# A change to a kernel

A Trainium2 kernel in Tile. Each change is traced through the code before it is run; then its result is given, and at the end why.

## The inputs

From the reference program:

~~~python
D_MODEL = 2048
BATCH = 1
SEQ = 256
DEPTH = 1
HEAD_DIM = 128
ATTN_Q_HEADS = 16
ATTN_KV_HEADS = 4
ATTN_GROUP = ATTN_Q_HEADS // ATTN_KV_HEADS
IDX_HEADS = 16
IDX_DIM = 64
TOPK_MAX = 256
Q_BLOCK = 128
RET_HEADS = 8
RET_QK_DIM = 128
RET_V_DIM = 256
RET_CHUNK = 128
ROPE_BASE = 10000.0
D_FF = 4 * D_MODEL
EPS = 1e-6
ATTN_W = ATTN_Q_HEADS * HEAD_DIM
KV_W = ATTN_KV_HEADS * HEAD_DIM
IDX_Q_W = IDX_HEADS * IDX_DIM
RET_QK_W = RET_HEADS * RET_QK_DIM
RET_V_W = RET_HEADS * RET_V_DIM
IN_SPLITS = (ATTN_W, KV_W, KV_W, IDX_Q_W, IDX_DIM, IDX_HEADS,
             RET_QK_W, RET_QK_W, RET_V_W, RET_V_W, D_MODEL, D_MODEL)
D_IN = ATTN_W + 2 * KV_W + IDX_Q_W + IDX_DIM + IDX_HEADS + 2 * RET_QK_W + 2 * RET_V_W + 2 * D_MODEL
kernel_name = "hybrid_dsa_retention_gated_block"
_drawn_inputs = setup_inputs
def setup_inputs(seed: int = 0) -> dict:
    key = jax.random.key(seed)
    ks = jax.random.split(key, 14)
    def w(k, shape, fan_in):
        return jax.random.normal(k, shape, jnp.float32) * fan_in ** -0.5
    def gain(k, shape):
        return 1.0 + 0.02 * jax.random.normal(k, shape, jnp.float32)
    return {
        "x": jax.random.normal(ks[0], (BATCH, SEQ, D_MODEL), jnp.float32),
        "ln1_g": gain(ks[1], (DEPTH, D_MODEL)),
        "w_in": w(ks[2], (DEPTH, D_MODEL, D_IN), D_MODEL),
        "q_norm_g": gain(ks[3], (DEPTH, HEAD_DIM)),
        "k_norm_g": gain(ks[4], (DEPTH, HEAD_DIM)),
        "ret_gn_g": gain(ks[5], (DEPTH, RET_V_W)),
        "ret_gn_b": 0.02 * jax.random.normal(ks[6], (DEPTH, RET_V_W), jnp.float32),
        "w_up_attn": w(ks[7], (DEPTH, ATTN_W, D_MODEL), ATTN_W),
        "w_up_ret": w(ks[8], (DEPTH, RET_V_W, D_MODEL), RET_V_W),
        "w_out": w(ks[9], (DEPTH, D_MODEL, D_MODEL), D_MODEL),
        "ln2_g": gain(ks[10], (DEPTH, D_MODEL)),
        "w_ff1": w(ks[11], (DEPTH, D_MODEL, D_FF), D_MODEL),
        "w_ff2": w(ks[12], (DEPTH, D_FF, D_MODEL), D_FF),
    }
def setup_inputs(seed=0):
    import zlib
    import numpy as np
    out = dict(_drawn_inputs(seed))
    spreads = {}
    factors = {'ln1_g': 2.672,
     'q_norm_g': 8.0,
     'k_norm_g': 8.0,
     'ret_gn_g': 8.0,
     'ret_gn_b': 8.0,
     'ln2_g': 9.87}
    for name, (base, spread) in spreads.items():
        noise = np.random.default_rng([zlib.crc32(name.encode()), seed]).standard_normal(out[name].shape)
        drawn = base * np.exp(spread * noise) if base else spread * noise
        out[name] = __import__('jax').numpy.asarray(drawn.astype(out[name].dtype))
    for name, factor in factors.items():
        out[name] = (out[name] * factor).astype(out[name].dtype)
    return out
~~~

## The kernel

This version passes the check below. Parts that the changes do not touch are left out, as marked.

~~~python
import math
from contextlib import ExitStack, nullcontext
import numpy as np
import concourse.bass as bass
import concourse.tile as tile
from concourse import mybir
from concourse._compat import with_exitstack
F32 = mybir.dt.float32
F32R = mybir.dt.float32r
I32 = mybir.dt.int32
U16 = mybir.dt.uint16
AF = mybir.ActivationFunctionType
ALU = mybir.AluOpType
AX = mybir.AxisListType
P = 128
D = 2048
S = 256
T = S // P
DK = D // P
BN = 512
HD = 128
NKV = 4
GRP = 4
IH = 16
ID = 64
RH = 8
RD = 128
RV = 256
DFF = 4 * D
KC, HC = 4, 2
FG = 8
NG = DFF // (FG * P)
TOPK = min(256, S // 4)
EPS = 1e-6
BIG = 1e30
GONE = -3e38
OFF_AQ, OFF_AK, OFF_AV, OFF_IQ = 0, 2048, 2560, 3072
OFF_RQ, OFF_RK, OFF_RV, OFF_RG, OFF_GA, OFF_GB = 4176, 5200, 6224, 8272, 10320, 12368
IN = 368
IW = 3 * IN
C_ID = 0
C_CM = 128
C_DEC = 256
C_END = 2304
# ... lines 45 to 65 left out
    return c, tab.reshape(P, -1)
def stream():
    b = []
    def cols(key, off, n):
        b.extend(((key, i), "w_in", 0, DK, off + i * BN, BN) for i in range(n))
    cols("AK", OFF_AK, 1)
    b += [(("I", i), "w_in", 0, DK, OFF_IQ + i * IN, IN) for i in range(3)]
    cols("AV", OFF_AV, 1)
    cols("AQ", OFF_AQ, 4)
    cols("RQ", OFF_RQ, 2)
    cols("RK", OFF_RK, 2)
    for key, off in (("GA", OFF_GA), ("GB", OFF_GB)):
        for u in range(2):
            for q, (k0, i) in QUARTERS.items():
                b += [((q, (key, u), h), "w_in", k0 + h * KC, KC, off + (2 * u + i) * BN, BN) for h in range(HK // KC)]
    b += [(("UA", i), "w_up_attn", 0, DK, i * BN, BN) for i in range(4)]
    cols("RG", OFF_RG, 4)
    cols("RV", OFF_RV, 4)
    b += [(("UR", i), "w_up_ret", 0, DK, i * BN, BN) for i in range(4)]
    b += [(("O", i), "w_out", 0, DK, i * BN, BN) for i in range(4)]
    b += [(("F1", i), "w_ff1", 0, DK, i * BN, BN) for i in (1, 0)]
    for g in range(1, NG):
        for q, (k0, i) in QUARTERS.items():
            b += [((q, g, h), "w_ff1", k0 + h * KC, KC, g * FG * P + i * BN, BN) for h in range(HK // KC)]
    for g in range(NG):
        for i in range(D // BN):
            b += [(("F2", g, i, h), "w_ff2", g * FG + h * KC, KC, i * BN, BN) for h in F2_HALVES]
    return b
HK = DK // 2
QUARTERS = {"A": (0, 0), "B": (0, 1), "C": (HK, 1), "D": (HK, 0)}
X11, X12, X22, G5, G6, G3, G7, X21 = 0, 1, 2, 3, 4, 5, 6, 6
PRODUCTS = ((X11, "A"), (G5, "A"), (G7, "B"), (G3, "C"), (G6, "C"), (X12, "D"), (X22, "D"))
ORDER = (0, 1, 3, 2, 4, 5, 6)
SUMS = {3: ("A", "B", 0), 6: ("A", "B", 1), 9: ("B", "C", 0), 12: ("B", "C", 1),
        15: ("C", "A", 0), 18: ("C", "A", 1), 22: ("D", "C", 0), 25: ("D", "C", 1)}
TIED = {(("GA", 0), ("A", "B", 1)): 4, (("GA", 0), ("B", "C", 0)): 8, (("GA", 1), ("B", "C", 0)): 2, (("GA", 1), ("B", "C", 1)): 4,
        (1, ("A", "B", 1)): 4, (1, ("B", "C", 0)): 4, (1, ("C", "A", 0)): 4}
F2_HALVES = (1, 0)
F2_COLS = [(i, h) for h in F2_HALVES for i in range(2)] + [(i, h) for i in range(2, D // BN) for h in F2_HALVES]
def merged(g):
    f = iter([("F2", g - 1, i, h, s) for i, h in F2_COLS for s in range(KC // HC)])
    out = []
    for n, p in enumerate(ORDER):
        for h in range(HK // KC):
            out += [("Q", g, n, h, s) for s in range(KC // HC)]
            out.append(next(f))
        if p == 4:
            out.append(next(f))
    return out + list(f)
PAIR = (("UR", 0), ("UR", 1))
OPAIR = (("O", 0), ("O", 1))
OTILES = {"A": (OPAIR[0], 0), "B": (OPAIR[1], 0), "C": (OPAIR[1], 1), "D": (OPAIR[0], 1)}
OSUMS = {2: ("A", "B"), 5: ("B", "C"), 8: ("C", "A"), 12: ("D", "C")}
OMIX = [("S", 0, 0), ("S", 0, 1), (OPAIR[0], 2, 0), (OPAIR[0], 2, 1), ("S", 1, 0), ("S", 1, 1), ("S", 2, 0), ("S", 2, 1),
        ("S", 3, 0), ("S", 3, 1), (OPAIR[0], 3, 0), ("S", 4, 0), ("S", 4, 1), (OPAIR[0], 3, 1), ("S", 5, 0), ("S", 5, 1),
        (OPAIR[1], 2, 0), (OPAIR[1], 2, 1), ("S", 6, 0), ("S", 6, 1), (OPAIR[1], 3, 0), (OPAIR[1], 3, 1)]
PARTS = ((0, 1), (2,), (3,))
F1_PARTS = ((1, (0, 1, 2)), (0, (0,)), (1, (3,)), (0, (1, 2, 3)))
BESIDE = {"GA": "UA", "GB": "RG"}
def beside(key, u):
    f = iter([((BESIDE[key], 2 * u + i), h, s) for i in (1, 0) for h in range(DK // KC) for s in range(KC // HC)])
    begin = (key, u) == ("GA", 0)
    out = [next(f) for _ in range(4 if begin else 0)]
    for n, p in enumerate(ORDER):
        for h in range(HK // KC):
            out += [("Q", (key, u), n, h, s) for s in range(KC // HC)]
            if not begin or 2 * n + h not in (0, 10, 13):
                out.append(next(f))
        if p == 4:
            out.append(next(f))
    return out + list(f)
@with_exitstack
def block_kernel(ctx, tc, cst, rot, xt, gains, w, x, ret_gn_g, ret_gn_b, out):
    nc = tc.nc
    x, out = x[0], out[0]
    cp = ctx.enter_context(tc.tile_pool(name="cp", bufs=1))
    wp = ctx.enter_context(tc.tile_pool(name="wp", bufs=1))
    rp = ctx.enter_context(tc.tile_pool(name="rp", bufs=1, side="right"))
    sp = ctx.enter_context(tc.tile_pool(name="sp", bufs=1, side="right"))
    px = ctx.enter_context(tc.tile_pool(name="px", bufs=1, side="right"))
    ap = [ctx.enter_context(tc.tile_pool(name="a0", bufs=1)), tc.alloc_tile_pool(name="a1", bufs=1, reuse_waits="tile")]
    ep = tc.alloc_tile_pool(name="ep", bufs=1, side="right", reuse_waits="tile")
    dp = ctx.enter_context(tc.tile_pool(name="dp", bufs=1, space=bass.MemoryType.DRAM))
    PS = {}
    def banks(**n):
        for pool in reversed(list(PS.values())):
            pool.release()
        PS.clear()
        for name, bufs in n.items():
            PS[name] = tc.alloc_tile_pool(name=name + str(len(uid)), bufs=bufs, space=bass.MemoryType.PSUM, reuse_waits="tile")
        uid.append(0)
    uid = [0]
    ONE = dict(pm=4, pt=2, pa=2)
    TWO = dict(pf=4, pq=3, pt=1)
    THREE = dict(pq=4, pf=4)
    banks(**ONE)
    W_NORM, W_SOFT, W_GN, W_CROSS, W_ROWS, W_LAST, W_QUERY, W_PROBS, W_INDEX = 3, 5, 7, 8, 7, 6, 5, 5, 5
    n_stg, n_mid, n_sm = 8, {"ep": 12, "e4": 20, "e5": 14}, 24
    late = {"ep": ep, "stg": ep}
    n_stage = [0]
    def nm(s):
        uid[0] += 1
        return f"{s}_{uid[0]}"
    def stage(shape=(P, BN)):
        n_stage[0] += 1
        pool, bufs = (late["stg"], 2 if late["stg"] is not late.get("f2") else 4) if n_stage[0] % 4 == 0 and "stg" in late else (sp, n_stg - 2)
        return pool.tile(list(shape), F32, tag="stg", name=nm("stg"), bufs=bufs)
    def mid(shape, dtype=F32):
        return late["ep"].tile(list(shape), dtype, tag="mid", name=nm("mid"), bufs=n_mid[late["ep"].name])
    def small(w):
        return sp.tile([P, w], F32, tag="small", name=nm("small"), bufs=n_sm)
    def psum_t():
        return PS["pt"].tile([P, BN], F32, tag="pt", name=nm("pt"))
    def psum_a():
        return PS["pa"].tile([P, BN], F32, tag="pa", name=nm("pa"))
    def act_pair(slot):
        a = ap[slot].tile([P, DK, 2, S], F32R, tag="act", name=nm("act"))
        return a[:, :, 0, :], a[:, :, 1, :], a
    work = []
    def step():
        for g in list(work):
            if next(g, work) is work:
                work.remove(g)
    def drain():
        while work:
            step()
    gT = cp.tile([P, 2 * DK + 2], F32, name="gT")
    nc.scalar.dma_start(gT, gains)
    g1, g2 = gT[:, 0:DK], gT[:, DK:2 * DK]
    gq, gk = gT[:, 2 * DK:2 * DK + 1], gT[:, 2 * DK + 1:2 * DK + 2]
    xts = px.tile([P, DK, S], F32, tag="big2", name="xts")
    nc.scalar.dma_start(xts[:, :1, :], xt[:, :1, :])
    xsb = [stage() for _ in range(T * 4)]
    csb = cp.tile([P, C_DEC], F32, name="csb")
    ident = csb[:, C_ID:C_ID + P]
    cmk = csb[:, C_CM:C_CM + P]
    warm = cp.tile([P, P], F32, name="warm")
    nc.vector.memset(warm, 0.0)
    wps = psum_a()
    for _ in range(11):
        nc.tensor.matmul(wps[:, :P], warm, warm, start=True, stop=True)
    wout = small(8)
    nc.scalar.activation(wout, warm[:, :8], AF.Copy)
    nc.vector.memset(warm, 1.0)
    at, B, use, off = {}, {}, [], 0
    for key, name, _, nk, _, n in stream():
        B[key] = (nk, n)
        for h in range(nk // KC):
            at[key, h] = (w[off:off + KC * P * n].rearrange("(p c n) -> p c n", p=P, c=KC), n)
            if name != "w_ff2" and key[0] not in QUARTERS and key[0] not in BESIDE.values() and key not in PAIR + OPAIR and key[0] != "F1":
                use += [(z, h, s) for s in range(KC // HC) for z in {("AK", 0): (), ("I", 0): (("AK", 0), key)}.get(key, (key,))]
            off += KC * P * n
        if key == ("RG", 3):
            use += [z for gate in BESIDE for u in range(2) for z in beside(gate, u)]
        if key == PAIR[-1]:
            use += [(z, h, s) for part in PARTS for z in PAIR for h in part for s in range(KC // HC)]
        if key == OPAIR[-1]:
            use += OMIX
        if key == ("F1", 0):
            use += [(("F1", i), h, s) for i, part in F1_PARTS for h in part for s in range(KC // HC)]
    for g in range(1, NG):
        use += merged(g)
    use += [("F2", NG - 1, i, h, s) for i, h in F2_COLS for s in range(KC // HC)]
    def tile_of(item):
        if item[0] == "Q":
            return (PRODUCTS[ORDER[item[2]]][1], item[1], item[3]), 0
        if item[0] == "F2":
            return item[:4], 0
        if item[0] == "S":
            return OTILES[PRODUCTS[ORDER[item[1]]][1]]
        return item[0], item[1]
    def sum_of(item):
        if item[0] == "Q":
            one = SUMS.get(4 * item[2] + 2 * item[3] + item[4])
            if one:
                return [((x, item[1], one[2]), 0) for x in one[:2]]
        if item[0] == "S":
            return [OTILES[x] for x in OSUMS.get(2 * item[1] + item[2], ())]
        return []
    loads, first_use, last_use = [], [], {}
    for i, item in enumerate(use):
        for key in [tile_of(item)] + sum_of(item):
            last_use[key] = i
            if key not in loads[-64:]:
                loads.append(key)
                first_use.append(i)
    one, two = loads.index((("B", ("GA", 0), 1), 0)), loads.index((("UA", 1), 2))
    loads.insert(two, loads.pop(one))
    first_use.insert(two, min(first_use.pop(one), first_use[two]))
    assert one > two and len(loads) == len(set(loads)) == len(at)
    raws, parts, lows = {}, {}, []
    next_load, next_split, now, second_w, n_second = [0], [0], [0], [0], [0]
    quarter, fourth, slots = {}, set(), [-1] * 4
    def ring(key):
        return key[0][0] in BESIDE.values() or (key[0][0] == "F2" and key[0][1] < NG - 1)
    LOAD_AHEAD, SPLIT_AHEAD = 8, 2
    HT = KC // HC
    XROWS = (3, 5, 6, 7)
    def load(i):
        key = loads[i]
        src, n = at[key]
        if ring(key):
            r = raws[key] = late["rawc"][:, second_w[0] % 2]
            second_w[0] += 1
        else:
            j = min(range(4), key=lambda z: slots[z])
            pool, tag, bufs = rp, f"raw{j}", 1
            if key[0][0] in QUARTERS:
                phase = type(key[0][1])
                quarter[phase] = quarter.get(phase, 0) + 1
# ... lines 276 to 279 left out
            r = raws[key] = pool.tile([P, KC, BN], F32, tag=tag, name=nm("raw"), bufs=bufs)
        if i >= 2 * DK // KC:
            nc.sync.dma_start(r[:, :, :n], src)
        elif i % 2:
# ... lines 284 to 295 left out
    def split(i):
        item = use[i]
        key, h = tile_of(item), item[-1]
# ... lines 299 to 304 left out
        pool, bufs = wp, 3
        if i % 4 == 3 and "f1" in late and (late["f1_to"] is None or i < late["f1_to"]):
            pool, bufs = late["f1"], 1
            fourth.add(i)
        hi = pool.tile([P, HC, BN], F32R, tag="whi", name=nm("whi"), bufs=bufs)
        lo = pool.tile([P, HC, BN], F32R, tag="wlo", name=nm("wlo"), bufs=bufs)
# ... lines 311 to 316 left out
    def room(i):
        if ring(loads[i]):
            return second_w[0] - n_second[0] // HT < 2
        return loads[i][0][0] in QUARTERS or min(slots) < next_split[0]
    def depth(i):
        j = i + (3 - i) % 4
        return SPLIT_AHEAD + (j in fourth or (j == i + 3 and "f1" in late and (late["f1_to"] is None or j < late["f1_to"])))
    def ahead(i):
        while True:
            while next_load[0] < len(loads) and first_use[next_load[0]] <= i + LOAD_AHEAD and room(next_load[0]):
                load(next_load[0])
                next_load[0] += 1
            if next_split[0] >= min(len(use), i + depth(i) + 1):
                break
            n_second[0] += ring(tile_of(use[next_split[0]]))
            split(next_split[0])
            next_split[0] += 1
    def weights(what):
        i = now[0]
        assert use[i] == what, (use[i], what)
        now[0] += 1
        ahead(i)
        return parts.pop(i)
    def run_block(key, act, before=None, ps=None, k0=0, k1=None):
        nk, n = B[key]
        ps = ps or [PS["pm"].tile([P, BN], F32, tag="pm", name=nm("pm")) for _ in range(T)]
        for k in range(k0, k1 or nk):
            if k % HC == 0:
                ws = weights((key, k // KC, k % KC // HC))
            if before:
                before(k)
            step()
            products(ps, [p[:, :n] for p in (ws[0][:, k % HC], ws[1][:, k % HC])], [act(k, t) for t in range(T)], k == 0, k == nk - 1)
        return [p[:, :n] for p in ps]
    def products(ps, ws, xs, first, last, skip=False):
        hi, lo = ws
        for p, (h, l) in zip(ps, xs):
            d = p[:, :hi.shape[-1]]
            nc.tensor.matmul(d, h, hi, start=first, stop=False, skip_group_check=skip)
            nc.tensor.matmul(d, h, lo, start=False, stop=False, skip_group_check=skip)
            nc.tensor.matmul(d, l, hi, start=False, stop=last, skip_group_check=skip)
    def of(a):
        return lambda k, t: tuple(z[:, k, t * P:(t + 1) * P] for z in a[:2])
    def rsqrt(v, n, mul):
        a, y, u = small(n), small(n), small(n)
        nc.vector.tensor_scalar(a, v, mul, EPS, op0=ALU.mult, op1=ALU.add)
        nc.vector.tensor_scalar(y.bitcast(I32), a.bitcast(I32), -0.5, float(0x5F3759DF), op0=ALU.mult, op1=ALU.add)
        for _ in range(3):
            nc.vector.tensor_tensor(u, y, y, op=ALU.mult)
            nc.vector.scalar_tensor_tensor(u, u, -0.5, a, op0=ALU.mult, op1=ALU.mult)
            nc.vector.scalar_tensor_tensor(y, u, 1.5, y, op0=ALU.add, op1=ALU.mult)
        return y
    def split_into(act, k0, nk, t, ps):
        src = ps.rearrange("p (c i) -> p c i", c=nk)
        hi = act[0][:, k0:k0 + nk, t * P:(t + 1) * P]
        lo = act[1][:, k0:k0 + nk, t * P:(t + 1) * P]
        nc.scalar.activation(hi, src, AF.Copy)
        nc.vector.tensor_tensor(lo, src, hi.bitcast(F32), op=ALU.subtract)
    def split_pair(dst, src):
        nc.scalar.activation(dst[0], src, AF.Copy)
        nc.vector.tensor_tensor(dst[1], src, dst[0].bitcast(F32), op=ALU.subtract)
    def interleaved(a):
        return a.bitcast(U16).rearrange("p (j h) -> p h j", h=2)
    def planes(a):
        return a.bitcast(U16).rearrange("p (h j) -> p h j", h=2)
    def turned(src, halves, wait, tied=False, dst=None, mirror=None):
# ... lines 383 to 387 left out
        for _ in range(wait):
            yield
        with tc.issue_after(late["split"]):
            if dst is None or len(dst.shape) == 2:
                nc.scalar.activation(interleaved(halves if dst is None else dst), planes(mirror), AF.Copy)
            else:
                nc.scalar.activation(dst.bitcast(U16).rearrange("p c (i h) -> p h c i", h=2), planes(mirror).rearrange("p h (c i) -> p h c i", i=P), AF.Copy)
    def turn_in(act, k0, t, src, tile_for, wait, land=W_CROSS, tied=False, mirror=None):
        for _ in range(wait):
            yield
        halves = tile_for((P, BN))
        yield from turned(src, halves, land, tied, mirror=mirror)
        split_into(act, k0, 4, t, halves)
    hT = act_pair(0)
    ss1 = small(T * 4)
    def prepare(k):
        for c in range(k + 2 if k else 0, min(k + 3, DK)):
            g, src = g1[:, c:c + 1], xts[:, c, :]
            nc.scalar.activation(hT[0][:, c, :], src, AF.Copy, scale=g)
            nc.vector.scalar_tensor_tensor(hT[1][:, c, :], src, g, hT[0][:, c, :].bitcast(F32),
                                           op0=ALU.mult, op1=ALU.subtract)
    def squares(k):
        if k == 6:
            nc.sync.dma_start(csb, cst[:, :C_DEC])
        for i in {8: (0, 1), 10: (2, 3), 11: (4, 5), 13: (6, 7)}.get(k, ()):
            nc.scalar.activation(xsb[i], xsb[i], AF.Square, accum_out=ss1[:, i:i + 1])
    psK, psI = ([PS["pm"].tile([P, BN], F32, tag="pm", name=nm("pm")) for _ in range(T)] for _ in range(2))
    for k in range(0, DK, HC):
        run_block(("AK", 0), of(hT), before=lambda c: (prepare(c), squares(c)), ps=psK, k0=k, k1=k + HC)
        psI = run_block(("I", 0), of(hT), ps=psI, k0=k, k1=k + HC)
    ss = small(T)
    nc.vector.tensor_reduce(ss, ss1.rearrange("p (t i) -> p t i", t=T), axis=AX.X, op=ALU.add)
    r1 = cp.tile([P, T], F32, name="r1")
    nc.vector.tensor_copy(r1, rsqrt(ss, T, 1.0 / D))
    rows = [r1[:, t:t + 1] for t in range(T)]
    rho = cp.tile([P, 1], F32, name="rho")
    nc.vector.reciprocal(rho, rows[0])
    nc.vector.tensor_tensor(rho, rho, rows[1], op=ALU.mult)
    def evict(dst, ps, t, func=AF.Copy):
        nc.scalar.activation(dst, ps, func, scale=rows[t])
    def evicted(ps, t):
        a = stage()
        evict(a, ps, t)
        return a
    def query_scales(ps, r):
        hs = small(4 * T)
        for t in range(T):
            sq = stage()
            nc.scalar.activation(sq, ps[t], AF.Square, scale=rows[t])
            nc.vector.tensor_reduce(hs[:, 4 * t:4 * t + 4], sq.rearrange("p (h d) -> p h d", h=4), axis=AX.X, op=ALU.add)
            yield
        y = rsqrt(hs, 4 * T, 1.0 / HD)
        for t in range(T):
            c = slice(4 * t, 4 * t + 4)
            nc.vector.tensor_scalar(r[:, c], y[:, c], rows[t], HD ** -0.5, op0=ALU.mult, op1=ALU.mult)
# ... lines 443 to 455 left out
    kT = ep.tile([P, NKV, S], F32, tag="kT", name="kT")
    vv = px.tile([P, 2, T, NKV * HD], F32R, tag="big2", name="vv")
    gqk = cp.tile([P, 1], F32, name="gqk")
    nc.vector.tensor_tensor(gqk, gq, gk, op=ALU.mult)
    def key_heads(tiles):
        yield from row_heads(tiles)
        for _ in range(W_NORM):
            yield
        for t, a in enumerate(tiles):
            work.append(key_tile(t, a))
    def key_tile(t, a):
        for _ in range(2 * t):
            yield
        halves = ep.tile([P, BN], F32, tag="halves", name=nm("halves"), bufs=2)
        yield from turned(a, halves, W_CROSS + 2)
        nc.scalar.activation(kT[:, :, t * P:(t + 1) * P], halves.rearrange("p (h i) -> p h i", h=4), AF.Copy, scale=gqk)
    work.append(key_heads([evicted(psK[t], t) for t in range(T)]))
    iqs = ep.tile([P, T, IW], F32, tag="big", name="iqs")
    turned_iq = set()
    def index_tile(t, half):
        for _ in range(t if half else 4 + 2 * t):
            yield
        if "iqT" not in late:
            late["ik2"] = mid([P, T, 2, ID])
            late["iqT"] = ep.tile([P, IH // 2, S], F32, tag="a1", name="iqT")
        c = IH // 4
        dst = late["iqT"][:, half * c:(half + 1) * c, t * P:(t + 1) * P]
        yield from turned(iqs[:, t, half * BN:(half + 1) * BN], stage(), W_INDEX + t if half else W_CROSS, dst=dst)
        turned_iq.add((t, half))
    for i in range(3):
        ps = run_block(("I", i), of(hT)) if i else psI
        for t in range(T):
            evict(iqs[:, t, i * IN:(i + 1) * IN], ps[t], t)
# ... lines 489 to 491 left out
    def indexer():
        ik2, iqT = late["ik2"], late["iqT"]
        iw = cp.tile([P, T, IH], F32, name="iw")
# ... lines 495 to 497 left out
        for _ in range(3):
            yield
        ps = psum_t()
# ... lines 501 to 504 left out
        def logits(t, h0):
            n = (t + 1) * P
            per = BN // n
            banks = [z() for z in (psum_a, psum_t) for _ in range(2)]
            for a in range(2 * per):
                for e in range(2):
                    c = a % per * n
                    nc.tensor.matmul(banks[a // per * 2 + e][:, c:c + n],
                                     iqT[e * ID:(e + 1) * ID, h0 // 2 + a, t * P:(t + 1) * P],
                                     ikT[e * ID:(e + 1) * ID, :n], start=True, stop=True)
            rl = [stage() for _ in banks]
            for r, b in zip(rl, banks):
# ... lines 517 to 519 left out
        for t, h0, needs in ((1, 0, {(1, 0)}), (0, 0, {(0, 0), (0, 1)}), (1, IH // 2, {(1, 1)})):
            while not needs <= turned_iq:
                yield
            for _ in range(0 if t else 2):
# ... lines 524 to 546 left out
        for t in range(T):
            n = (t + 1) * P
            m = ep.tile([P, n], F32, tag=f"mb{t}", name=f"mb{t}")
# ... lines 550 to 554 left out
        keys = late["keys"] = ep.tile([P, 2, NKV, S], F32R, tag="a1", name="keys")
# ... lines 556 to 559 left out
    work.append(indexer())
    ps = run_block(("AV", 0), of(hT))
    for t in range(T):
        evict(vv[:, 0, t, :], ps[t], t)
# ... lines 564 to 566 left out
    def query_tile(j, t, ps, r):
        halves = stage()
        yield from turned(ps, halves, W_QUERY + (j == 0) + t, mirror=stage())
        q = halves.rearrange("p (h i) -> p h i", h=GRP)
        if t:
            q = [mid([P, GRP, P], F32R) for _ in range(2)]
            split_pair(q, halves.rearrange("p (h i) -> p h i", h=GRP))
        for _ in range(2 if t or not j else 1):
            yield
        work.append(attend_tile(j, t, q, r))
    def attend_tile(j, t, qT, r):
        while "keys" not in late:
            yield
        keys = late["keys"]
# ... lines 581 to 584 left out
        for h0 in range(0, GRP, per):
            s = mid([P, per, n])
            ps = psum_a()
            for a in range(per):
                d = ps[:, a * n:(a + 1) * n]
                if t:
                    products([d], [keys[:, z, j, :] for z in range(2)], [[z[:, h0 + a, :] for z in qT]], True, True)
                else:
                    nc.tensor.matmul(d, qT[:, h0 + a, :], kT[:, j, :n], start=True, stop=True)
            nc.vector.tensor_tensor(s, ps.rearrange("p (a s) -> p a s", a=per),
                                    mb[t].unsqueeze(1).to_broadcast([P, per, n]), op=ALU.add)
# ... lines 596 to 606 left out
        for _ in range(W_SOFT):
            yield
        pTs = []
        by_dma = not t and j < NKV - 1
        if by_dma:
            halves = ep.tile([P, BN], F32, tag="halves", name=nm("halves"), bufs=2)
# ... lines 613 to 626 left out
        yield
        po = psum_a()
        for c, pT in enumerate(pTs):
            products([po], pT, [tuple(vv[:, a, c, j * HD:(j + 1) * HD] for a in range(2))], c == 0, c == t)
        split_into(oT, GRP * j, GRP, t, po)
    for j in range(NKV):
        ps = run_block(("AQ", j), of(hT))
        r = cp.tile([P, GRP * T], F32, name=nm("r"))
        tiles = [query_tile(j, t, ps[t], r) for t in range(T)]
        for z in tiles:
            next(z)
        work.extend(tiles)
        work.append(query_scales(ps, r))
    rqkd = dp.tile([P, 2, 2, T, BN], F32, name="rqkd")
    mgd, sgbd, sgd = (dp.tile([P, T, D], F32, name=z) for z in ("mgd", "sgbd", "sgd"))
    late["n_rot"] = late["scaled"] = 0
    def rotated(a, t, which, i):
        last = (which, i) == (1, 1)
        for _ in range(2 * t if last else (6, 5, 3)[2 * which + i]):
# ... lines 646 to 660 left out
        for _ in range(W_LAST if last else 2 * t):
            yield
        if not last:
            halves = e2.tile([P, BN], F32, tag="halves", name=nm("halves"), bufs=2)
        yield from turned(b, halves, W_CROSS if which == 0 else 6)
        nc.gpsimd.dma_start(rqkd[:, which, i, t], halves)
    def forms_h():
        diag, ps = stage((P, P)), psum_t()
        nc.vector.tensor_scalar(diag, ident, rho, None, op0=ALU.mult)
        nc.tensor.matmul(ps[:, :P], warm, diag, start=True, stop=True)
        nc.scalar.activation(ratio, ps[:, :P], AF.Copy)
        yield
        X2 = late["X2"] = gp.tile([P, 2, HK, P], F32, tag="g3", name="X2")
        def whole(d, t, half):
            hi, lo = (hT[a][:, half * HK:half * HK + HK, t * P:(t + 1) * P].bitcast(F32) for a in range(2))
            nc.vector.tensor_tensor(d, hi, lo, op=ALU.add)
        def put(g, d, a, b):
            nc.vector.tensor_tensor(d, a, b, op=ALU.subtract)
            nc.scalar.activation(g[0], d, AF.Copy)
            yield
            nc.vector.tensor_tensor(g[1], d, g[0].bitcast(F32), op=ALU.subtract)
            for _ in range(5):
                yield
        for half in range(2):
            whole(X2[:, half], 1, half)
            yield
            for q in range(0, HK, 4):
                z = X2[:, half, q:q + 4]
                nc.vector.tensor_tensor(z, z, ratio.unsqueeze(1).to_broadcast([P, 4, P]), op=ALU.mult)
                yield
        late["X2 made"] = True
        whole(X1, 0, 0)
        for _ in range(2):
# ... lines 694 to 698 left out
        for _ in range(2):
# ... lines 700 to 702 left out
        late["G3"] = gp.tile([P, 2, HK, P], F32R, tag="g3", name="G3")
        yield from put([late["G3"][:, a] for a in range(2)], tmp, tmp, X1)
        late["forms"] = True
    def scaled(b):
        assert late["X2 made"]
        late["scaled"] = b + 1
        z = late["X2"][:, b // 2, b % 2 * 4:b % 2 * 4 + 4]
        hi, lo = (hT[a][:, 4 * b:4 * b + 4, P:] for a in range(2))
        nc.scalar.activation(hi, z, AF.Copy)
        nc.vector.tensor_tensor(lo, z, hi.bitcast(F32), op=ALU.subtract)
    for which, key in ((0, "RQ"), (1, "RK")):
        for i in range(2):
            last = (which, i) == (1, 0)
            ps = run_block((key, i), of(hT), before=(lambda k: scaled(k // 4 - 1) if k in (4, 8, 12) else None) if last else None)
            if which == i == 0:
                drain()
                ep.release()
                gp = tc.alloc_tile_pool(name="gp", bufs=1, reuse_waits="tile")
                spare = [gp.tile([P, HC, BN], F32R, tag=z, name="spare_" + z) for z in ("whi", "wlo")]
                G = gp.tile([P, 3, 2, HK, P], F32R, name="G")
                late["stg"] = e2 = tc.alloc_tile_pool(name="e2", bufs=1, side="right", reuse_waits="tile")
                del late["stg"]
                ratio = e2.tile([P, P], F32, name="ratio")
                X1, tmp = (e2.tile([P, HK, P], F32, name=nm("X1")) for _ in range(2))
                late["rtab"] = e2.tile([P, 2, T, 2, RD], F32, name="rtab")
                late["rawc"] = px.tile([P, 2, KC, BN], F32, tag="big2", name="rawc")
# ... lines 729 to 740 left out
    def form_h(f, k):
        if f == G3:
            return tuple(late["G3"][:, a, k, :] for a in range(2))
        if f >= G5:
            f -= f > G3
            return tuple(G[:, f - G5, a, k, :] for a in range(2))
        t, k0 = {X11: (0, 0), X12: (0, HK), X22: (1, HK)}[f]
        return tuple(hT[a][:, k0 + k, t * P:(t + 1) * P] for a in range(2))
    def first(item, b, e, form, put):
        _, g, n, h, s = item
        p = ORDER[n]
        ws = weights(item)
        step()
        own = (p, h, s) in [(0, 0, 0), (1, 0, 0), (2, 0, 0), (6, 0, 0)]
        to = {3: 1, 4: 2, 5: 0}.get(p, p)
        if own:
            b[p] = PS["pq"].tile([P, BN], F32, tag="pq", name=nm("pq"))
        for c in range(HC):
            products([b[to]], (ws[0][:, c], ws[1][:, c]), [form(PRODUCTS[p][0], h * KC + s * HC + c)], own and c == 0,
                     (h, s, c) == (HK // KC - 1, HT - 1, HC - 1), True)
        if (h, s) != (HK // KC - 1, HT - 1):
            return
# ... lines 763 to 778 left out
    def branch(item, act):
        (_, i), h, s = item
        ws = weights(item)
        step()
        if (h, s) == (0, 0):
            acc[i] = [PS["pf"].tile([P, BN], F32, tag="pf", name=nm("pf")) for _ in range(T)]
        for c in range(HC):
            k = h * KC + s * HC + c
            products(acc[i], (ws[0][:, c], ws[1][:, c]), [act(k, t) for t in range(T)], k == 0, k == DK - 1)
    def gated(u, done, ready):
        for t, i in list(ready):
            if done[i] == DK // HC:
                z = ready.pop((t, i))
                with tc.issue_after(lows[-1]):
                    nc.vector.tensor_tensor(z, acc[2 * u + i][t], z, op=ALU.mult)
                nc.gpsimd.dma_start(mgd[:, t, (2 * u + i) * BN:(2 * u + i + 1) * BN], z)
    def silu(i):
        for t in range(T):
            z = stage()
            evict(z, acc[i][t], t, AF.Sigmoid)
            nc.vector.scalar_tensor_tensor(z, acc[i][t], rows[t], z, op0=ALU.mult, op1=ALU.mult)
            nc.gpsimd.dma_start(sgd[:, t, i * BN:(i + 1) * BN], z)
    for gate, u in ((z, u) for z in BESIDE for u in range(2)):
        b, e, ready, done = {}, {}, {}, [0, 0]
        def put(*ys):
            for (t, i), z, src in ys:
                evict(z, src, t, AF.Sigmoid)
                if gate == "GA":
                    ready[t, i] = z
                else:
                    nc.gpsimd.dma_start(sgbd[:, t, (2 * u + i) * BN:(2 * u + i + 1) * BN], z)
        for item in beside(gate, u):
            if item[0] == "Q":
                if "f2" not in late:
                    while late["n_rot"] < T or "forms" not in late:
                        step()
                    e2.release()
                    late["f2"] = e3 = tc.alloc_tile_pool(name="e3", bufs=1, side="right", reuse_waits="tile")
                first(item, b, e, form_h, put)
            else:
                branch(item, of(oT if gate == "GA" else hT))
                i = item[0][1] - 2 * u
                done[i] += 1
                if gate == "GB" and done[i] == DK // HC:
                    silu(item[0][1])
            gated(u, done, ready)
        assert not ready
    drain()
    for z in ("f1", "f2", "f1_to"):
# ... lines 828 to 832 left out
    late["ep"] = late["stg"] = e4 = tc.alloc_tile_pool(name="e4", bufs=1, side="right", reuse_waits="tile")
    rqT = e4.tile([P, RH, S], F32, tag="rqT", name="rqT")
    rk = px.tile([P, RH * (S + 2 * P)], F32, tag="big2", name="rk")
    rkT = rk[:, :RH * S].rearrange("p (h s) -> p h s", h=RH)
    dec = rk[:, RH * S:].rearrange("p (h z i) -> p h z i", h=RH, z=2)
    def decayed(j, am):
        h0 = 2 * j
        for _ in range((16, 8, 8, 1)[j]):
            yield
        psA = [psum_a() for _ in range(T)]
        for t, ps in enumerate(psA):
            n = S - t * P
            for a in range(2):
                nc.tensor.matmul(ps[:, a * n:(a + 1) * n], rkT[:, h0 + a, t * P:(t + 1) * P], rqT[:, h0 + a, t * P:], start=True, stop=True)
        for t, ps in enumerate(psA):
            w = T - t
# ... lines 849 to 852 left out
    def retain(j, gb, rv, sg, am):
        for _ in range(2):
            yield
        ys = []
        for t in range(T):
            psy = psum_a()
            for a in range(2):
                c = slice(a * RV, (a + 1) * RV)
                for u in range(t + 1):
                    m = slice((a * (T - u) + t - u) * P, (a * (T - u) + t - u + 1) * P)
                    products([psy[:, c]], [v[:, c] for v in rv[u]], [[z[:, m] for z in am[u]]], u == 0, u == t)
            y = stage()
            nc.scalar.activation(y, psy, AF.Copy)
# ... lines 866 to 868 left out
    def halves(shape):
        return e4.tile(list(shape), F32, tag="halves", name=nm("halves"), bufs=2)
# ... lines 871 to 894 left out
    for j in range(4):
# ... lines 896 to 913 left out
        work.append(decayed(j, am))
        ps = run_block(("RV", j), of(hT))
        rv = []
        for t in range(T):
# ... lines 918 to 921 left out
        work.append(retain(j, gb, rv, sg, am))
    mT = act_pair(0)
    pair = {}
    def kept(shape):
        return sp.tile(list(shape), F32, tag="stg", name=nm("stg"), bufs=n_stg - 2)
    def gates(i):
        ms = [mid([P, BN]) for _ in range(T)]
        for t, m in enumerate(ms):
            nc.gpsimd.dma_start(m, mgd[:, t, i * BN:(i + 1) * BN])
            nc.gpsimd.dma_start(sgb[:, t, i * BN:(i + 1) * BN], sgbd[:, t, i * BN:(i + 1) * BN])
        return ms
    for part in PARTS[:-1]:
        for _, i in PAIR:
            pair[i] = run_block(("UR", i), of(rT), ps=pair.get(i), k0=part[0] * KC, k1=(part[-1] + 1) * KC)
    drain()
    e4.release()
    late["f2"] = ctx.enter_context(tc.tile_pool(name="f2", bufs=1, side="right", reuse_waits="tile"))
    og = [late["f2"].tile([P, 2, 2, KC, P], F32R, tag="rawb", name=nm("og"), bufs=2) for _ in range(2)]
    late["ep"] = late["stg"] = e5 = tc.alloc_tile_pool(name="e5", bufs=1, side="right", reuse_waits="tile")
    sgb = px.tile([P, T, D], F32, tag="big2", name="sgb")
    mss = [gates(z) for z in range(2)]
    whole = {}
    def turn_whole(i, t, src):
        for _ in range(2 + 2 * t):
            yield
        halves = mid((P, BN))
        yield from turned(src, halves, W_CROSS)
        split_into(mT, 4 * i, 4, t, halves)
        whole[t, i] = halves
    def out_forms():
# ... lines 952 to 965 left out
    for i in range(4):
        ms = mss[i] if i in pair else gates(i)
        ps = run_block(("UR", i), of(rT), ps=pair.get(i), k0=PARTS[-1][0] * KC if i in pair else 0)
        for t, m in enumerate(ms):
            g = sgb[:, t, i * BN:(i + 1) * BN]
# ... lines 971 to 974 left out
            elif i < 3:
                work.append(turn_in(mT, 4 * i, t, m, mid, 2 + 2 * t))
            else:
                tails.append(turn_in(mT, 4 * i, t, m, kept, 0, 7, mirror=kept((P, BN))))
                next(tails[-1])
    x2 = px.tile([P, T, D], F32, tag="big2", name="x2")
    for t in range(T):
# ... lines 982 to 987 left out
    late["f1"] = ctx.enter_context(tc.tile_pool(name="f1", bufs=1, reuse_waits="tile"))
    late["stg"] = late["f2"]
    sums = dp.tile([P, T, D], F32, name="sums")
    ss2 = cp.tile([P, T * 4], F32, name="ss2")
    xf = late["f1"].tile([P, 2, len(PRODUCTS), HK, P], F32R, tag="xf", name="xf")
    xr = []
    def both(i, src, n=1, cols=slice(None)):
        hi, lo = (xf[:, a, i:i + n, cols, :] for a in range(2))
        nc.scalar.activation(hi, src, AF.Copy)
        nc.vector.tensor_tensor(lo, src, hi.bitcast(F32), op=ALU.subtract)
    crossed = [0] * 4
    def cross(i, t):
        for _ in range((2 if i < 3 else 1) + t):
            yield
        half, c0 = divmod(4 * i, HK)
        while not xr:
            yield
        yield from turned(x2[:, t, i * BN:(i + 1) * BN], stage(), W_ROWS, dst=xr[half][:, t, c0:c0 + 4, :].rearrange("p c s -> p (c s)"))
        crossed[i] += 1
    def scaled_rows(i):
        half, c0 = divmod(4 * i, HK)
        while crossed[i] < T or "across" not in late:
            yield
        for k in range(4):
            z = xr[half][:, :, c0 + k, :]
            nc.vector.scalar_tensor_tensor(z, z, g2[:, 4 * i + k:4 * i + k + 1], late["across"], op0=ALU.mult, op1=ALU.mult)
    def next_norm(i):
        yield from scaled_rows(i)
        yield
        half, c0 = divmod(4 * i, HK)
        for t in range(T):
            both(((X11, X21), (X12, X22))[half][t], xr[half][:, t:t + 1, c0:c0 + 4, :], 1, slice(c0, c0 + 4))
    def forms():
        late["rawc"] = px.tile([P, 2, KC, BN], F32, tag="big2", name="rawc")
        ga, gb = (late["rawc"][:, j].rearrange("p c n -> p (c n)").rearrange("p (a k s) -> p a k s", a=2, k=HK) for j in range(2))
        sub = lambda d, a, b: nc.vector.tensor_tensor(d, a, b, op=ALU.subtract)
        sub(ga[:, 0], xr[0][:, 1], xr[1][:, 1])
        both(G5, ga[:, 0:1])
        for _ in range(5):
            yield
        sub(gb[:, 0], xr[0][:, 0], ga[:, 0])
        both(G6, gb[:, 0:1])
        for _ in range(5):
            yield
        sub(gb[:, 1], xr[1][:, 0], gb[:, 0])
        both(G3, gb[:, 1:2])
        for _ in range(5):
            yield
        sub(xr[0][:, 1], xr[0][:, 1], xr[0][:, 0])
        late["g7"] = xr[0][:, 1:2]
    def spread_rs():
        diag = stage((P, S))
        for t in range(T):
            nc.vector.tensor_scalar(diag[:, t * P:(t + 1) * P], ident, rs[:, t:t + 1], None, op0=ALU.mult)
        for _ in range(3):
            yield
        ps, across = psum_t(), stage((P, S))
        nc.tensor.matmul(ps[:, :S], warm, diag, start=True, stop=True)
        nc.scalar.activation(across, ps[:, :S], AF.Copy)
        late["across"] = across.rearrange("p (t s) -> p t s", t=T)
    def out_form(f, k):
        if f in (X11, X12, X22):
            t, k0 = {X11: (0, 0), X12: (0, KC), X22: (1, KC)}[f]
            return tuple(mT[a][:, k0 + k, t * P:(t + 1) * P] for a in range(2))
        f = {G5: 0, G6: 1, G3: 2, G7: 3}[f]
        return tuple(og[f // 2][:, f % 2, a, k] for a in range(2))
    def block_of(t, i):
        return x2[:, t, i * BN:(i + 1) * BN]
    def out_mixed():
        b, e = {z: PS["pm"].tile([P, BN], F32, tag="pm", name=nm("pm")) for z in (0, 1, 6, 2)}, {}
        add = lambda d, a, c, op=ALU.add: nc.vector.tensor_tensor(d, a, c, op=op)
        pss = [b[0], b[6]], [b[1], b[2]]
        for item in OMIX:
            ws = weights(item)
            if item[0] != "S":
                (_, i), h, q = item
                for c in range(HC):
                    step()
                    for t in range(T):
                        products([pss[i][t]], (ws[0][:, c], ws[1][:, c]), [of(mT)(h * KC + q * HC + c, t)],
                                 (t, i, h, q, c) == (1, 0, 2, 0, 0), (i, h, q, c) == (1, 3, 1, 1), True)
                continue
            _, n, q = item
            step()
            p = ORDER[n]
            to = {3: 1, 4: 2, 5: 0}.get(p, p)
            for c in range(HC):
                products([b[to]], (ws[0][:, c], ws[1][:, c]), [out_form(PRODUCTS[p][0], q * HC + c)],
                         p < 3 and (q, c) == (0, 0), (p, q, c) in ((5, 1, 1), (6, 1, 1)), True)
            if not q:
                continue
            if p < 3:
                e[p] = stage()
                nc.scalar.activation(e[p], b[p], AF.Copy)
            if p == 1:
                add(e[1], e[1], e[0], ALU.subtract)
                add(block_of(1, 1), block_of(1, 1), e[1])
            elif p == 4:
                add(e[0], b[2], e[0], ALU.subtract)
                add(e[2], e[0], e[2], ALU.subtract)
                add(block_of(1, 0), block_of(1, 0), e[0], ALU.subtract)
                add(block_of(0, 1), block_of(0, 1), e[2])
            elif p == 6:
                yield pss[0]
        yield pss[1]
    mixed_out = out_mixed()
    for i in range(4):
        ps = next(mixed_out) if i < 2 else run_block(("O", i), of(mT))
        if i == 1:
            xr.extend(late["f2"].tile([P, T, HK, P], F32, tag="rawb", name=nm("xr"), bufs=2) for _ in range(2))
        for t in range(T):
            z = block_of(t, i)
            nc.vector.tensor_tensor(z, ps[t], z, op=ALU.add)
            junk = stage()
            nc.scalar.activation(junk, z, AF.Square, accum_out=ss2[:, 4 * t + i:4 * t + i + 1])
            nc.scalar.dma_start(sums[:, t, i * BN:(i + 1) * BN], z)
            if i < 3:
                work.append(cross(i, t))
        if i == 2:
            ss = small(T)
            nc.vector.tensor_reduce(ss, ss2.rearrange("p (t i) -> p t i", t=T)[:, :, :3], axis=AX.X, op=ALU.add)
            rs = cp.tile([P, T], F32, name="rs")
            nc.vector.tensor_copy(rs, rsqrt(ss, T, 1.0 / (3 * BN)))
            work.append(spread_rs())
            for k in range(3):
                work.append(next_norm(k))
    drain()
    hid = act_pair(0)
    q2 = cp.tile([P, T], F32, name="q2")
    def norm_end():
        yield from next_norm(3)
        yield from forms()
        ss = small(T)
        nc.vector.tensor_reduce(ss, ss2.rearrange("p (t i) -> p t i", t=T), axis=AX.X, op=ALU.add)
        rec = small(T)
        nc.vector.reciprocal(rec, rs)
        nc.vector.tensor_tensor(rec, rec, rsqrt(ss, T, 1.0 / D), op=ALU.mult)
        nc.vector.tensor_tensor(q2, rec, rec, op=ALU.mult)
    for t in range(T):
        work.append(cross(3, t))
    work.append(norm_end())
    def squared(y, src):
        nc.scalar.activation(y, src, AF.Relu)
        nc.scalar.activation(y, y, AF.Square)
        return y
    def put(*new):
        for (t, i), z, src in new:
            ys[t, i] = squared(z, src)
        for (t, i), _, _ in new:
            hidden(g, t, i)
    def form(f, k):
        return tuple(xf[:, a, f, k, :] for a in range(2))
    def hidden(g, t, i):
        act, y = [z[:, g % 2 * FG:] for z in hid[:2]], ys.pop((t, i))
        wait, room, land = (1 + 2 * t, spread if g or not i else stage, 7 if g or i else 4 + t)
        if g and not i:
            wait, land = {1: ((7, 6), (2, 7)), NG - 1: ((3, 4), (0, 2))}.get(g, ((4, 9), (1, 8)))[t]
        work.append(turn_in(act, 4 * i, t, y, room, wait, land, g > 0))
    def spread(shape):
        return late["f2"].tile(list(shape), F32, tag="stg", name=nm("halves"), bufs=4)
    blocks = ((X11, X21), (X12, X22))
    ys = {}
    up = {}
    for i, part in F1_PARTS:
        up[i] = run_block(("F1", i), lambda k, t: form(blocks[k // HK][t], k % HK), ps=up.get(i),
                          k0=part[0] * KC, k1=(part[-1] + 1) * KC)
        if part[-1] < DK // KC - 1:
            continue
        for t in range(T):
# ... lines 1157 to 1165 left out
    def last_block(ws, h, s):
        g, i = NG - 1, D // BN - 1
        final.append((ws, h * KC + s * HC))
        ends = [(0, slice(0, BN), final[-1:])]
        if len(final) == FG // HC:
            ends += [(1, c, final) for c in (slice(0, BN // 2), slice(BN // 2, BN))]
        for t, cols, items in ends:
            ps, z = (z[t][:, cols] for z in (acc[i], acc["x", i]))
            if cols.start:
                ps = PS["pq"].tile([P, BN], F32, tag="pq", name=nm("pq"))[:, cols]
            for w2, k0 in items:
                for c in range(HC):
                    n = [k for _, k in final].index(k0) * HC + c
                    products([ps], (w2[0][:, c, cols], w2[1][:, c, cols]), [of(hid)(g % 2 * FG + k0 + c, t)], n == 0, n == FG - 1)
            if len(final) == FG // HC:
                nc.vector.scalar_tensor_tensor(z, ps, q2[:, t:t + 1], z, op0=ALU.mult, op1=ALU.add)
                nc.scalar.dma_start(out[t * P:(t + 1) * P, i * BN:(i + 1) * BN][:, cols], z)
    def second(item):
        _, g, i, h, s = item
        ws = weights(item)
        step()
        if (h, s) == (F2_HALVES[0], 0):
            acc[i] = [PS["pf"].tile([P, BN], F32, tag="pf", name=nm("pf")) for _ in range(T)]
# ... lines 1189 to 1192 left out
        ps = acc[i]
        if (g, i) == (NG - 1, D // BN - 1):
            last_block(ws, h, s)
            return
        for c in range(HC):
            k = h * KC + s * HC + c
            products(ps, (ws[0][:, c], ws[1][:, c]), [of(hid)(g % 2 * FG + k, t) for t in range(T)],
                     (h, s, c) == (F2_HALVES[0], 0, 0), (h, s, c) == (F2_HALVES[-1], HT - 1, HC - 1))
        if (h, s) == (F2_HALVES[-1], HT - 1):
# ... lines 1202 to 1222 left out
_INS = ["x", "ret_gn_g", "ret_gn_b"]
_OUTS = [((1, S, D), "float32")]
def kernel(**inputs):
# ... lines 1226 to 1228 left out
    arrays, args = {}, []
    xt = np.asarray(inputs["x"])[0].reshape(S, DK, P).transpose(2, 1, 0)
    cols = [np.asarray(inputs[n])[0].reshape(-1, P).T for n in ("ln1_g", "ln2_g", "q_norm_g", "k_norm_g")]
    tiles = []
    for _, name, k0, nk, c0, n in stream():
# ... lines 1234 to 1238 left out
    for name, a in named:
        a = np.ascontiguousarray(a)
        arrays[f"in_{name}_dram"] = a
        args.append(nc.dram_tensor(f"in_{name}_dram", a.shape, mybir.dt.from_np(a.dtype), kind="ExternalInput").ap())
    for i, (shape, dtype) in enumerate(_OUTS):
        dt = mybir.dt.from_np(np.dtype(dtype))
        args.append(nc.dram_tensor(f"out_{i}_dram", shape, dt, kind="ExternalOutput").ap())
# ... lines 1246 to 1251 left out
~~~

## The check

Each version is built for the chip and then run in the instruction-level simulator with its race detector on. The run must end, and the outputs must be finite and agree with the reference within bounds. A version can fail by a data race, a semaphore race, a deadlock, NaN or inf, wrong values, a read of memory that it has not written, or a refusal by the build. The simulator fills memory that was never written with NaN and refuses most reads of bytes that still belong to an earlier tile. Tile gives a tile its slot at its first write; tiles of one tag take their slots in the order in which the code first writes them, while other ready work may be reordered; a deadlock over slots is found when the kernel is built.

## Change 1, to the kernel above

~~~diff
--- before.py
+++ after.py
@@ -116,9 +116,8 @@
 OPAIR = (("O", 0), ("O", 1))
 OTILES = {"A": (OPAIR[0], 0), "B": (OPAIR[1], 0), "C": (OPAIR[1], 1), "D": (OPAIR[0], 1)}
 OSUMS = {2: ("A", "B"), 5: ("B", "C"), 8: ("C", "A"), 12: ("D", "C")}
-OMIX = [("S", 0, 0), ("S", 0, 1), (OPAIR[0], 2, 0), (OPAIR[0], 2, 1), ("S", 1, 0), ("S", 1, 1), ("S", 2, 0), ("S", 2, 1),
-        ("S", 3, 0), ("S", 3, 1), (OPAIR[0], 3, 0), ("S", 4, 0), ("S", 4, 1), (OPAIR[0], 3, 1), ("S", 5, 0), ("S", 5, 1),
-        (OPAIR[1], 2, 0), (OPAIR[1], 2, 1), ("S", 6, 0), ("S", 6, 1), (OPAIR[1], 3, 0), (OPAIR[1], 3, 1)]
+OSTEPS = ("S0", (0, 2), (2, 0), "S1", (1, 2), "S2", "S3", (0, 3), "S4", (1, 3), "S5", (2, 1), "S6", (2, 2), (2, 3))
+OMIX = [("S", int(z[1]), q) if z[0] == "S" else (("O", z[0]), z[1], q) for z in OSTEPS for q in range(2)]
 PARTS = ((0, 1), (2,), (3,))
 F1_PARTS = ((1, (0, 1, 2)), (0, (0,)), (1, (3,)), (0, (1, 2, 3)))
 BESIDE = {"GA": "UA", "GB": "RG"}
@@ -212,7 +211,7 @@
         B[key] = (nk, n)
         for h in range(nk // KC):
             at[key, h] = (w[off:off + KC * P * n].rearrange("(p c n) -> p c n", p=P, c=KC), n)
-            if name != "w_ff2" and key[0] not in QUARTERS and key[0] not in BESIDE.values() and key not in PAIR + OPAIR and key[0] != "F1":
+            if name != "w_ff2" and key[0] not in QUARTERS and key[0] not in BESIDE.values() and key not in PAIR + OPAIR + (("O", 2),) and key[0] != "F1":
                 use += [(z, h, s) for s in range(KC // HC) for z in {("AK", 0): (), ("I", 0): (("AK", 0), key)}.get(key, (key,))]
             off += KC * P * n
         if key == ("RG", 3):
@@ -1056,16 +1055,19 @@
     def out_mixed():
         b, e = {z: PS["pm"].tile([P, BN], F32, tag="pm", name=nm("pm")) for z in (0, 1, 6, 2)}, {}
         add = lambda d, a, c, op=ALU.add: nc.vector.tensor_tensor(d, a, c, op=op)
-        pss = [b[0], b[6]], [b[1], b[2]]
+        pss = [b[0], b[6]], [b[1], b[2]], [psum_a() for _ in range(T)]
         for item in OMIX:
             ws = weights(item)
             if item[0] != "S":
                 (_, i), h, q = item
                 for c in range(HC):
                     step()
+                    k = h * KC + q * HC + c
                     for t in range(T):
-                        products([pss[i][t]], (ws[0][:, c], ws[1][:, c]), [of(mT)(h * KC + q * HC + c, t)],
-                                 (t, i, h, q, c) == (1, 0, 2, 0, 0), (i, h, q, c) == (1, 3, 1, 1), True)
+                        products([pss[i][t]], (ws[0][:, c], ws[1][:, c]), [of(mT)(k, t)],
+                                 (i, k) == (2, 0) or (t, i, h, q, c) == (1, 0, 2, 0, 0), i > 0 and k == DK - 1, True)
+                if i and k == DK - 1:
+                    yield i, pss[i]
                 continue
             _, n, q = item
             step()
@@ -1088,12 +1090,10 @@
                 add(block_of(1, 0), block_of(1, 0), e[0], ALU.subtract)
                 add(block_of(0, 1), block_of(0, 1), e[2])
             elif p == 6:
-                yield pss[0]
-        yield pss[1]
-    mixed_out = out_mixed()
-    for i in range(4):
-        ps = next(mixed_out) if i < 2 else run_block(("O", i), of(mT))
-        if i == 1:
+                yield 0, pss[0]
+        yield 3, run_block(("O", 3), of(mT))
+    for i, ps in out_mixed():
+        if i == 0:
             xr.extend(late["f2"].tile([P, T, HK, P], F32, tag="rawb", name=nm("xr"), bufs=2) for _ in range(2))
         for t in range(T):
             z = block_of(t, i)
~~~

### Trace

1. The hunks, in order.
 - `OSTEPS`/`OMIX`: the order of the output-projection items is rebuilt. Four items of `("O", 2)` per q pair are mixed in, and the `("O", 1)` items move earlier.
 - `use`: `("O", 2)` is left out of the plain list, as its items now come from `OMIX`.
 - `out_mixed`: `pss` gains two `psum_a()` tiles (tag `pa`). The start and stop flags are rewritten, and `(i, pss[i])` is yielded when k reaches 15.
 - Tail of `out_mixed`: `yield 0` at p == 6, then `yield 3, run_block(("O", 3), ...)`.
 - Consumer: it loops over the generator, and `xr` is allocated at i == 0.

2. `OMIX` expanded (each entry covers q = 0 and q = 1): S0, O0h2, O2h0, S1, O1h2, S2, S3, O0h3, S4, O1h3, S5, O2h1, S6, O2h2, O2h3. The old order was S0, O0h2, S1, S2, S3, O0h3 q0, S4, O0h3 q1, S5, O1h2, S6, O1h3. The block O1h2 has thus moved from after S5 to between S1 and S2.

3. Does `use` agree with what is consumed? `OMIX` is appended at `key == OPAIR[-1]`, that is `("O", 1)`. `("O", 2)` then adds nothing, and `("O", 3)` adds its plain items. The generator consumes `OMIX` and then runs `run_block(("O", 3), ...)`. `assert use[i] == what` therefore holds. Every O2 half 0 to 3 occurs, so `len(loads) == len(at)` is unaffected. Closed.

4. Are four raw slots enough? With `OSUMS`, A stays live through S4 (index 8), B through S3, and C from S2 to S6 (index 12).
 - At O1h2: A, B and O1h2.
 - At S3: A, B and C.
 - At O0h3: A, C and O0h3.
 - At S5: C and D.
 - At O2h1: C, D and O2h1.

 At most three are needed at once, so a fourth slot is free. The bodies of `load` and `split` are partly left out. On the printed lines, `min(slots) < next_split[0]` can be satisfied.

5. PSUM banks. `b` takes the four `pm` banks, and the new pair takes both `pa` banks (`pa=2`). Who else asks for `pa` meanwhile? `spread_rs` uses `psum_t`, and it is queued only at i == 2. The printed `retain` and `decayed` calls come before `drain()` and `e4.release()`. The body of `turned` is partly left out. `run_block(("O", 3), ...)` needs two `pm` slots, and all four tiles of `b` have been read by then. Nothing printed contends.

6. Start flags, accumulator by accumulator. The map is `to = {3: 1, 4: 2, 5: 0}.get(p, p)`, with `ORDER = (0, 1, 3, 2, 4, 5, 6)`.
 - `b[0]`: S0 has p = 0 and starts it. O0 with t = 0 adds, then S5 (p = 5) adds. Good.
 - `b[6]`: it is started by `(t, i, h, q, c) == (1, 0, 2, 0, 0)` in O0h2. S6 then adds without start, since p = 6 is not below 3. Good.
 - `b[1]`: S1 (p = 1) starts it. O1h2 with t = 0 comes right after, then S2 (p = 3) adds. The copy `e[1]` is taken at the end of S1, before O1h2 is issued, and Tile tracks the hazard. Good.
 - `pss[2]`: `(i, k) == (2, 0)` starts both t values, and k = 15 stops them. Good.

7. The remaining accumulator is `b[2]`, which is `pss[1][1]`. Who starts it, and when? Item S3 has n = 3 and `ORDER[3] = 2`, so `p < 3 and (q, c) == (0, 0)` gives start=True in S3 at q = 0, c = 0. Item O1h2 now stands before S2 and S3. Its trips for t = 1:
 - q = 0, c = 0: k = 8. The flag is `(1, 8) == (2, 0) or (1, 1, 2, 0, 0) == (1, 0, 2, 0, 0)`, which is False.
 - q = 1, c = 1: k = 11. The flag is again False.

 Twelve matmuls (four k, three products each) go to `b[2]` with no start. S3's first matmul then arrives with start=True on the same 128 by 512 output. The Trainium skill's PSUM page states that such a matmul clears the written bits of the bank over its quadrants and overwrites. The sum over k = 8 to 11 is gone.

8. Could that sum be put back later? After S3, `b[2]` receives S3, S4 (p = 4) and O1h3 with k = 12 to 15. O1h2 does not occur again. The consumer's `nc.vector.tensor_tensor(z, ps[t], z, op=ALU.add)` for i = 1, t = 1 reads this bank directly. Rows 128 to 255 of columns 512 to 1023 therefore lack four of sixteen k tiles of `w_out`, 512 of 2048 contraction terms. Nothing printed restores them.

9. Does the S3 overwrite also damage the Strassen parts? `e[2]` is copied after S3, and `add(e[0], b[2], e[0], ALU.subtract)` runs at p == 4. Both need `b[2]` to hold only the products p = 2 and p = 4. Because start wiped the early terms, and O1h3 comes only after S4, both reads get what they want. The fault stays in block (1, 1), before the norm spreads it over those rows.

10. Could the start-less matmuls be refused first? Their first write claims the `pm` slot, where an earlier block's bits may still be set. By the PSUM page they then add onto old bank contents, or overwrite where a bit is clear. No engine reads the bank before S3 replaces it, and `skip_group_check` is True. A refusal of the implicit accumulate as a read of an earlier tile is possible, but it is not shown by the printed lines.

11. Yield order: 1 after O1h3, then 0 after S6, 2 after O2h3, and 3.
 - Column 1 additions to `x2` are issued at p == 1 and p == 4, before yield 1.
 - `xr` reuses `og`'s `rawb` slots at yield 0, after the last `out_form` read in S6. `cross(1, t)` waits in `while not xr`.
 - The partial norm at i == 2 reads `ss2[:, :3]`, after columns 1, 0 and 2 are written.

 All three close.

12. Weighing. The loss in `b[2]` is certain on every schedule, because the PE issue order is fixed by data on one bank and S3's start follows O1h2. Half of the rows lose a quarter of one block's projection. That is far beyond rounding, and the values stay finite. A refusal of the accumulate onto an unclaimed bank ranks second. The forecast is that the build and run complete and the comparison with the reference fails.

Verdict before the run: it gives wrong values (chance of passing: 3 in 100).

### Result

The version read memory that it had not written, or went out of bounds.

~~~text
RuntimeError: Attempt to read data for psum tensor pm_1306_7067 (id: 138) accessed memory that's potentially conflicting with
  - pm_1276_6885 (line 341, id: 134)
~~~

## Trying a fix

Steps 7 and 10 found this fault: pm_1306_7067 (id 138) is `b[2]`, which O1h2 accumulates into without start. Its matmul reads bytes of pm_1276_6885 (line 341, id 134). A repair must put `(1, 2)` after S4, because S3 starts the bank and both partial reads need products alone.

~~~diff
--- before.py
+++ after.py
@@ -117,5 +117,5 @@
 OTILES = {"A": (OPAIR[0], 0), "B": (OPAIR[1], 0), "C": (OPAIR[1], 1), "D": (OPAIR[0], 1)}
 OSUMS = {2: ("A", "B"), 5: ("B", "C"), 8: ("C", "A"), 12: ("D", "C")}
-OSTEPS = ("S0", (0, 2), (2, 0), "S1", (1, 2), "S2", "S3", (0, 3), "S4", (1, 3), "S5", (2, 1), "S6", (2, 2), (2, 3))
+OSTEPS = ("S0", (0, 2), (2, 0), "S1", "S2", "S3", (0, 3), "S4", (1, 2), (1, 3), "S5", (2, 1), "S6", (2, 2), (2, 3))
 OMIX = [("S", int(z[1]), q) if z[0] == "S" else (("O", z[0]), z[1], q) for z in OSTEPS for q in range(2)]
 PARTS = ((0, 1), (2,), (3,))
~~~

S3 now starts `b[2]`, S4 adds, both partial reads are issued, and only then do O1h2 and O1h3 add, the last with stop. `b[1]` is started by S1 as before. `OMIX` feeds both `use` and the consumer, and at most three raw tiles are live. The remaining risk is a hidden fault in the change: cross(0) and cross(1) now hold stage tiles nearly together, and the left-out lines may use `pa`. Both look unlikely. Chance of passing: 80 in 100.

The patched version passed the check.

The run confirms that the patched order builds, runs and agrees with the reference; it was not run on a chip. The patch cures the fault: `b[2]` now takes its start in S3. It gives up O1h2 between S1 and S2, though both `("O", 1)` blocks still precede S5. "must put `(1, 2)` after S4" holds for the t = 1 products alone: at t = 0 they go to `b[1]`, which S1 starts.

## Why change 1 failed

A matmul without start adds to its destination where the written bits are set, as earlier matmuls into that bank can leave them, so there it reads the destination. The check refuses most reads of bytes that still belong to an earlier tile. Before the change `OMIX` placed `("O", 1)` after S5, behind S3's start.

A chip would be harmed (not run). By the Trainium skill's PSUM page, S3's start clears the bits and overwrites, so k = 8 to 11 would be lost from block (1, 1).

The trace in hindsight. Step 7 reached the right tile and order, but step 10 dismissed how it fails. It said "No engine reads the bank before S3 replaces it". The start-less matmul is itself that read where the written bits are set. Step 10 then called a refusal "not shown by the printed lines", although the check prints that rule. `b` draws its tiles from tag `pm`, whose four slots earlier `run_block` calls had used, so stale ownership was visible. `skip_group_check` was taken as some cover without evidence.

The refusal comes at O1h2, before any output is compared, so step 12's ranking fell with it. The lost sum in steps 7 and 8 is the same fault's later effect; the patched version does not have it.

Step 1's "Four items of `("O", 2)` per q pair" is miscounted: four h blocks times two q make eight items.

To carry over. When accumulation items are reordered, find for each PSUM tile the first matmul issued to it and check that this one carries start. If it does not, and the tile was not zeroed first, expect the simulator to refuse the accumulating read of a reused bank whose written bits are set. A start that comes later in the same sum drops what was added before it.
